# A change to a kernel

A Trainium2 kernel in raw Bass. Each change is traced through the code before it is run; then its result is given, and at the end why.

## The inputs

From the reference program:

~~~python
D_MODEL = 1024
BATCH = 1
SEQ = 256
DEPTH = 2
N_MIXERS = 2
D_FF = 2816
HG_HEADS = 8
HG_KEY = D_MODEL // HG_HEADS
HG_VAL = D_MODEL // HG_HEADS
HG_CHUNK = 64
FOX_HEADS = 16
FOX_HEAD_DIM = D_MODEL // FOX_HEADS
Q_BLOCK = 128
N_HG_LAYERS = (DEPTH + 1) // 2
N_FOX_LAYERS = DEPTH // 2
EPS = 1e-6
MASK_VALUE = -1e30
MIN_GATE = 1e-30
N_A_LAYERS = DEPTH // 2
N_B_LAYERS = DEPTH - N_A_LAYERS
CONV_WIDTH = 3
N_HEADS = 16
N_KV_GROUPS = 4
HEADS_PER_GROUP = N_HEADS // N_KV_GROUPS
HEAD_DIM = D_MODEL // N_HEADS
N_BRANCH = 3
CMP_BLOCK = 32
CMP_STRIDE = 16
CMP_HIDDEN = 2 * HEAD_DIM
SLC_BLOCK = 64
N_SELECT = 16
WINDOW = 512
N_BUCKETS = 32
MAX_EXACT = N_BUCKETS // 2
MAX_DISTANCE = 4096
NEG = -1e30
BIG = 1e30
_drawn_inputs = setup_inputs
def setup_inputs(seed=0):
    out = dict(first_inputs(seed))
    for name, value in second_inputs(seed + 1).items():
        if name != "x":
            out[name + "_2"] = value
    return out
def setup_inputs(seed=0):
    import zlib
    import numpy as np
    out = dict(_drawn_inputs(seed))
    spreads = {}
    factors = {'fox_q_norm_g': 5.418,
     'fox_k_norm_g': 6.003,
     'ffn1_norm_2': 5.656,
     'ffn2_norm_2': 8.0,
     'attn_q_norm_2': 8.0,
     'kv_norm_2': 8.0,
     'k_norm_2': 8.0,
     'cmp_pe_k_2': 8.0,
     'cmp_pe_v_2': 27.456,
     'rel_bias_2': 4.354}
    for name, (base, spread) in spreads.items():
        noise = np.random.default_rng([zlib.crc32(name.encode()), seed]).standard_normal(out[name].shape)
        drawn = base * np.exp(spread * noise) if base else spread * noise
        out[name] = __import__('jax').numpy.asarray(drawn.astype(out[name].dtype))
    for name, factor in factors.items():
        out[name] = (out[name] * factor).astype(out[name].dtype)
    return out
~~~

## The kernel

This version passes the check below. Parts that the changes do not touch are left out, as marked.

~~~python
from contextlib import ExitStack
import numpy as np
import concourse.bass as bass
import concourse.mybir as mybir
from concourse.alu_op_type import AluOpType as ALU
ACT = mybir.ActivationFunctionType
AX = mybir.AxisListType
F32 = mybir.dt.float32
F32R = mybir.dt.float32r
I32 = mybir.dt.int32
P = 128
D = 1024
# ... lines 13 to 42 left out
STAGES = ["ffn", "hgrn", "ffn", "ffn", "fox", "ffn", "ffn", "conv", "ffn", "kv", "ffn", "nsa", "ffn"]
# ... lines 44 to 49 left out
U = [0, 1, 3, 4, 5, 7, 8, 9, 11, 12, 13, 14, 16]
U_HGRN_O, U_FOX_O, U_CONV_Z, U_NSA_O = 2, 6, 10, 15
X = [0, 1, 2, 3, 4, 5, 6, 7, 8, None, 9, 10, 11]
DIAG = {S_HGRN: 0, S_FOX: 1, S_CONV: 2, S_KV: 3, S_NSA: 4}
GAIN = {S_HGRN: G_NORM + 8, S_FOX: G_NORM + 32, S_CONV: G_MIX, S_KV: G_KV, S_NSA: G_MIX + 8}
# ... lines 55 to 61 stand in the diff
    while c < NCH:
        paired = c in PAIRED.get(f, ())
        out.append(("S" if paired else "N", c))
        c += 2 if paired else 1
    return out
B11, B21, T2, T1, T3, B22, T4 = range(7)
A_S1, A_S2, A_S3, A_S4 = range(4)
def _count_operands():
    first, before, used, products = [], [], [], 0
    starts = {N0[S_FFN[f]] + c for f, c in PAIRS}
    for n in range(N_ALL + 1):
        first.append(len(used))
        before.append(products)
# ... lines 75 to 80 left out
    return first, before, used
OPN, PDN, USED = _count_operands()
T3_BY_POOL = [p for p, (f, c) in enumerate(PAIRS) if c != PAIRED[f][0] or f in (2, 4)]
# ... lines 84 to 103 left out
w_hi w_lo prod wo_hi wo_lo second acc narrow_mm
turned scaled xt_hi xt_lo squares ms root rstd diag x_new
# ... lines 106 to 117 left out
b11_in b12_in b21_in b22_in t3_in st_add st_t3 sa_raw ss_hi ss_lo st_cp st_c masks_in
own_act own_dve own_pool
""".split()
class Queue:
    def __init__(self, eng, own=None):
        self.e, self.own, self.n, self.met = eng, own, 0, {}
    def wait_ge(self, sem, value):
        if value > self.met.get(sem.name, 0):
            self.e.wait_ge(sem, value)
            self.met[sem.name] = value
# ... lines 128 to 131 left out
class Memory:
# ... lines 133 to 181 left out
    def area(self, at, *shape, parts=P):
        n = int(np.prod(shape))
# ... lines 184 to 189 left out
    def piece(self, tile, n, half, k=None):
        w, at = self.source[n][1], (OPN[n] + half) % 4
        if k is None:
# ... lines 193 to 196 left out
    def pair_views(self):
        self.up0, self.sa1, self.p1s = self.area(0, CW), self.area(CW, CW), self.area(14336, CW)
# ... lines 199 to 202 left out
        self.silu0 = self.silu_[:].rearrange("p a b -> p (a b)")
# ... lines 204 to 207 left out
    def scaled_x(self, s, t):
        return self.xg0 if t == 0 and S_FFN.index(s) in PAIRED else self.xg
    def h_of(self, f, c, t):
        for a in PAIRED.get(f, ()):
# ... lines 212 to 222 left out
        at = 13312
# ... lines 224 to 323 left out
def sp_program(g, sp):
    plain = [n for n in range(N_ALL) if n not in PAIR_CHUNKS]
    def chunk(i):
        if i == len(plain):
            return
        src, w = g.source[plain[i]]
        for half in range(2):
            if i:
                sp.wait_ge(g.w_lo, 4 * (OPN[plain[i - 1]] + half) + 4)
            for to, view in src(half):
                sp.e.dma_start(to(g.raw[:, half, :, 0:w]), view).then_inc((g.landed0, g.landed1)[half], 16)
    def out(m, dst, src):
        sp.wait_ge(g.wo_lo, 2 * m)
        sp.e.dma_start(dst, src).then_inc(g.landed_out, 16)
    weights = ffn_weights(g.t)
    def block(p, i):
        f, c = PAIRS[p]
        v = weights[f][0].rearrange("(k p) (g n) -> p k g n", p=P, g=2)
        if p:
            op = OPN[N0[S_FFN[PAIRS[p - 1][0]]] + PAIRS[p - 1][1]]
            sp.wait_ge(g.w_lo, 4 * (op + (T1, T3, T4, B22)[i]) + 4)
            sp.wait_ge(g.st_add, 3 * p)
        sp.e.dma_start(g.blocks[i], v[:, i // 2 * 4:i // 2 * 4 + 4, i % 2, c * FC:(c + 2) * FC]).then_inc(
            (g.b11_in, g.b12_in, g.b21_in, g.b22_in)[i], 16)
# ... lines 348 to 352 left out
    chunk(0)
    f, i, p = 0, 0, 0
    for s, kind in enumerate(STAGES):
        if kind == "ffn":
            w_out = weights[f][1].rearrange("(c k p) n -> c p k n", p=P, k=FC // P)
            def w_out_chunk(c):
                if f == 7 and c == 0:
# ... lines 360 to 393 stand in the diff
                    if next_pair_early(p):
                        for which in (0, 1, 3, 2):
                            block(p + 1, which)
# ... lines 397 to 402 stand in the diff
            f += 1
            continue
        if kind in ("fox", "nsa"):
            w, c0, wd, m = ((g.t["fox_w_in"][0], 4 * D, FOX_HEADS, M_FOX) if kind == "fox" else
                            (g.t["attn_w_q_2"][0], D, 3 * NSA_HEADS, M_NSA))
            out(m, g.narrow(g.raw_out, wd), w[:, c0:c0 + wd].rearrange("(k p) n -> p k n", p=P))
        for c in range(CHUNKS[kind]):
            i += 1
            chunk(i)
    o = g.t["out"].rearrange("o (t p) d -> p (o t) d", p=P)
    for t in range(NT):
        for half in range(2):
            cols = slice(half * CW, (half + 1) * CW)
            sp.wait_ge(g.x_new, 4 * X[-1] + 2 * t + half + 1)
            sp.e.dma_start(o[:, t, cols], g.x[:, t, cols]).then_inc(g.stored, 16)
    sp.wait_ge(g.stored, 64)
def conv_z(split):
    return split[:].rearrange("p a b -> p (a b)").rearrange("p (k n) -> p k n", k=KT)
def pe_product(g, pe, n, t, out, u, w=CW, feature_major=False, slot=None, both=False):
# ... lines 422 to 446 left out
    last.then_inc(g.prod, 1)
def act_split(g, act, n, half, k=None):
# ... lines 449 to 451 left out
    if OPN[n] + half >= 4:
        act.wait_ge(g.prod, USED[OPN[n] + half - 4])
    w = g.source[n][1]
    raw = g.raw[:, half, :, 0:w] if k is None else g.raw[:, half, k, 0:w]
    act.e.activation(g.piece(g.wh, n, half, k), raw, ACT.Copy).then_inc(g.w_hi, 4 if k is None else 1)
def dve_split(g, dve, n, half, k=None):
    if n == N_ALL:
        return
    dve.wait_ge(g.w_hi, 4 * (OPN[n] + half) + (4 if k is None else k + 1))
    w = g.source[n][1]
    raw = g.raw[:, half, :, 0:w] if k is None else g.raw[:, half, k, 0:w]
    dve.e.tensor_tensor(g.piece(g.wl, n, half, k), raw, g.piece(g.wh, n, half, k).bitcast(F32),
                        ALU.subtract).then_inc(g.w_lo, 4 if k is None else 1)
def elementwise_chunk(g, q, split, n, read, slot=None, by_tile=False, between=None):
    for t in range(2):
# ... lines 467 to 475 left out
        read(t)
def x_tile(g, t, k):
    return g.x[:, t, k * P:(k + 1) * P]
def pe_wait_x(g, pe, s, t, half):
    before = s - 2 if s > 0 and STAGES[s - 1] == "kv" else s - 1
    if s == 0:
        pe.wait_ge((g.x_in0, g.x_in1)[t], 16)
    elif STAGES[before] == "ffn":
        pe.wait_ge(g.x_new, 4 * X[before] + 2 * t + half + 1)
    else:
        pe.wait_ge(g.x_new, 4 * X[before] + 2 * half + t + 1)
def act_wait_x(g, act, s, t, half):
    before = s - 2 if s > 0 and STAGES[s - 1] == "kv" else s - 1
    if s == 0:
        act.wait_ge((g.x_in0, g.x_in1)[t], 16)
    elif STAGES[before] == "ffn":
        act.wait_ge(g.x_new, 4 * X[before] + 2 * t + half + 1)
    else:
        act.wait_ge(g.x_new, 4 * X[before] + 2 * half + t + 1)
# ... lines 495 to 518 left out
def act_high(g, act, s, t, half):
    act.wait_ge(g.scaled, 4 * S_FFN.index(s) + 2 * t + half + 1)
    act.wait_ge(g.prod, PDN[N0[s]] - (1 if s == S_FFN[6] and t == 0 else 0))
    act.e.activation(g.xt_hi_[:, 4 * half:4 * half + 4, t * P:(t + 1) * P],
                     g.scaled_x(s, t)[:, half, :].rearrange("p (k n) -> p k n", k=4), ACT.Copy).then_inc(g.xt_hi, 4)
def dve_scaled(g, dve, s, t, half, gain):
# ... lines 525 to 527 left out
    dve.wait_ge(g.ss_lo, 4 * len([f for f in PAIRED if S_FFN[f] < s]))
# ... lines 529 to 549 left out
def act_mixer_turn_x(g, act, s):
# ... lines 551 to 554 left out
    act.wait_ge(g.prod, PDN[N0[s]])
# ... lines 556 to 571 left out
def dve_ms(g, dve, s, t):
    dve.wait_ge(g.squares, 4 * R[s] + 2 * t + 2)
    dve.e.tensor_scalar(g.sums[:, t, 2:3], g.sums[:, t, 0:1], 1.0 / D, EPS, ALU.mult, ALU.add).then_inc(g.ms, 1)
# ... lines 575 to 604 left out
def act_turn_o(g, act, u, n, t, half):
    act.wait_ge(g.turned, 4 * turned_before(u) + 2 * t + half + 1)
    act.wait_ge(g.prod, PDN[n] + t + 1)
# ... lines 608 to 614 left out
def early_tile(j, turn):
    if j in (KT + 4, KT + 6):
        turn((j - KT - 4) // 2)
def pe_out(g, pe, s, u, n, both=False, free=None, late_tile=None):
    for c in range(2):
        for t in range(NT):
            if c:
                pe.wait_ge(g.x_new, 4 * X[s] + t + 1)
# ... lines 623 to 629 left out
def dve_out(g, dve, s, n):
    for c in range(2):
        def read(t):
            cols = slice(c * CW, (c + 1) * CW)
            dve.wait_ge(g.prod, PDN[n + c] + t + 1)
            dve.e.tensor_tensor(g.x[:, t, cols], g.bank[t][:], g.x[:, t, cols], ALU.add).then_inc(g.x_new, 1)
        elementwise_chunk(g, dve, dve_split, n + c, read)
def pe_pair(g, pe, f, p, turn, second, q, pending):
    s, c = S_FFN[f], PAIRS[p][1]
    n, u, j = N0[S_FFN[f]] + c, U[S_FFN[f]], list(PAIRED).index(f)
    x = lambda half, t: tuple(v[:, 4 * half:4 * half + 4, t * P:(t + 1) * P] for v in (g.xt_hi_, g.xt_lo_))
    a, y, z = g.bank[0], g.bank[1], g.tr[1]
    def product(bank, of_x, i):
        op = OPN[n] + i
        pe.wait_ge(g.w_lo, 4 * op + 4)
        hi, lo = of_x
        wh, wl, mm = g.wh[:, op % 4], g.wl[:, op % 4], pe.e.matmul
        for k in range(KT // 2):
            mm(bank[:], hi[:, k], wh[:, k], start=k == 0, stop=False)
            mm(bank[:], hi[:, k], wl[:, k], start=False, stop=False)
# ... lines 650 to 656 stand in the diff
    product(z, x(0, 0), B11)
# ... lines 658 to 667 stand in the diff
    product(a, summed(A_S4), B22)
    pe.wait_ge(g.st_c, 7 * p + 3)
    product(z, x(1, 1), T4)
    second(q)
def pe_ffn(g, pe, f, slot=None, chunks=1):
# ... lines 673 to 676 left out
    def turn(c):
        if c == 0 and f == 0:
            pe.wait_ge(g.other_gains, 1)
        if c in PAIRED.get(f, ()):
            pe.wait_ge(g.h, 22 * f + 2 * c + 4)
        for t in range(NT):
            pe.wait_ge(g.h, 22 * f + 2 * c + t + 1)
        pe.wait_ge(g.ht_lo, 12 * f + c)
        for i in range(FC // P):
            for t in range(NT):
                at = i * NT + t
                ins = pe.e.transpose(g.tr[0][:, at * P:(at + 1) * P], g.h_of(f, c, t)[:, i * P:(i + 1) * P], g.ident[:])
        ins.then_inc(g.h_turned, 1)
    def second(c):
        if c == 0 and f == 5:
            pe.wait_ge(g.kv_rows, 1)
        elif c == 0 and f == 6:
            pe.wait_ge(g.kv_gelu, 2)
            pe.wait_ge(g.kv_vc, 1)
            pe.wait_ge(g.kv_kc, 1)
            pe.wait_ge(g.kv_vcb, 2)
        pe.wait_ge(g.ht_lo, 12 * f + c + 1)
        pe.wait_ge(g.wo_lo, 2 * m_of(f, c) + 2)
        for t in range(NT):
            for half in range(2):
                a, cols = 2 * t + half, slice(half * CW, (half + 1) * CW)
                for i in range(FC // P):
                    at = i * NT + t
                    mm, o = pe.e.matmul, g.accs[a][:]
                    mm(o, g.hth[:, at, :], g.oh[:, i, cols], start=(c == 0 and i == 0), stop=False)
                    mm(o, g.hth[:, at, :], g.ol[:, i, cols], start=False, stop=False)
                    ins = mm(o, g.htl[:, at, :], g.oh[:, i, cols], start=False, stop=False)
        ins.then_inc(g.second, 2)
    before, pending, all_units = None, None, units(f)
    for at, (form, c) in enumerate(all_units):
        after = all_units[at + 1][0] if at + 1 < len(all_units) else None
        if form == "S":
            pe_pair(g, pe, f, PAIRS.index((f, c)), turn, second, c - 1, pending)
            before, pending = form, None
            continue
        slot_c = (lambda j, c=c: slot(2 * KT * c + j)) if slot and c < chunks else None
        if before == "S" and after is None:
            turn(c - 2)
        for t in range(NT):
            if slot_c:
                slot_c(t * KT)
            if before == "S":
                pe.wait_ge(g.st_c, 7 * PAIRS.index((f, c - 2)) + 6 - t)
# ... lines 725 to 727 left out
            if t == 0 and c:
                if before == "S" and after is None:
                    second(c - 2)
                    turn(c - 1)
                elif before == "S":
                    turn(c - 2)
                else:
                    if pending is not None:
                        second(pending)
                    turn(c - 1)
        if before == "S" and after is None:
            pending = None
        elif before == "S":
            second(c - 2)
            turn(c - 1)
            pending = c - 1
        elif after == "S":
            pending = c - 1
        elif 0 < c < NCH - 1:
            second(c - 1)
            pending = None
        before = form
    for c in (NCH - 2, NCH - 1):
        for i in range(FC // P):
# ... lines 752 to 766 left out
            if c == NCH - 1:
                continue
            ins.then_inc(g.second, 1)
# ... lines 770 to 779 left out
def act_block(g, act, p, i):
    f, c = PAIRS[p]
    op = OPN[N0[S_FFN[f]] + c] + i
    if i in (B11, B21, B22):
        act.wait_ge({B11: g.b11_in, B21: g.b21_in, B22: g.b22_in}[i], 16 * (p + 1))
    elif i == T3:
        wait_t3(g, act, p)
    else:
        act.wait_ge(g.st_add, 3 * p + {T2: 1, T4: 2, T1: 3}[i])
    act.wait_ge(g.prod, USED[op - 4])
    act.e.activation(g.wh[:, op % 4], g.block_of(i), ACT.Copy).then_inc(g.w_hi, 4)
def dve_block(g, dve, p, i):
    f, c = PAIRS[p]
    op = OPN[N0[S_FFN[f]] + c] + i
    dve.wait_ge(g.w_hi, 4 * op + 4)
    dve.e.tensor_tensor(g.wl[:, op % 4], g.block_of(i), g.wh[:, op % 4].bitcast(F32), ALU.subtract).then_inc(g.w_lo, 4)
def dve_block_sum(g, dve, p, i):
# ... lines 797 to 799 left out
    if i == T3:
# ... lines 801 to 804 left out
        dve.e.tensor_tensor(b12, b12, b22, ALU.add).then_inc(g.st_t3, 1)
    elif i == T2:
        wait_t3(g, dve, p)
        dve.wait_ge(g.w_lo, 4 * (op + B11) + 4)
        dve.e.tensor_tensor(b11, b11, b12, ALU.add).then_inc(g.st_add, 1)
    elif i == T4:
        dve.wait_ge(g.w_lo, 4 * (op + B21) + 4)
        dve.wait_ge(g.st_add, 3 * p + 1)
        dve.e.tensor_tensor(b21, b21, b11, ALU.add).then_inc(g.st_add, 1)
    else:
        dve.wait_ge(g.b22_in, 16 * (p + 1))
        dve.wait_ge(g.w_lo, 4 * (op + T2) + 4)
        dve.wait_ge(g.st_add, 3 * p + 2)
        dve.e.tensor_tensor(b11, b11, b22, ALU.subtract).then_inc(g.st_add, 1)
def pool_pairs(g, pool, f):
    w = ffn_weights(g.t)[f][0].rearrange("(k p) (g n) -> p k g n", p=P, g=2)
    for p, (owner, c) in enumerate(PAIRS):
        if owner == f and p in T3_BY_POOL:
            pool.wait_ge(g.b12_in, 16 * (p + 1))
# ... lines 824 to 835 stand in the diff
    s, j = S_FFN[f], list(PAIRED).index(f)
    a11, a12, a21, a22 = g.xg0[:, 0, :], g.xg0[:, 1, :], g.xg[:, 0, :], g.xg[:, 1, :]
    dve.wait_ge(g.scaled, 4 * f + 4)
    dve.wait_ge(g.xt_lo, 16 * U[s] + 16)
    if i == A_S1:
        dve.wait_ge(g.ss_lo, 4 * j)
        dve.e.tensor_tensor(g.sa1, a22, a21, ALU.subtract).then_inc(g.sa_raw, 1)
    elif i == A_S2:
        dve.wait_ge(g.sa_raw, 4 * j + 1)
        dve.e.scalar_tensor_tensor(a22, g.sa1, -1.0, a11, ALU.mult, ALU.subtract).then_inc(g.sa_raw, 1)
    elif i == A_S3:
        dve.wait_ge(g.sa_raw, 4 * j + 2)
        dve.e.tensor_tensor(a21, a11, a21, ALU.subtract).then_inc(g.sa_raw, 1)
    else:
        dve.wait_ge(g.sa_raw, 4 * j + 3)
        dve.e.scalar_tensor_tensor(a12, a12, -1.0, a22, ALU.mult, ALU.subtract).then_inc(g.sa_raw, 1)
def act_ffn(g, act, f, slot=None, first=None, loads=None, chunks=1):
# ... lines 853 to 861 left out
    def used_out(c):
        if c:
            act.wait_ge(g.second, 20 * f + 2 * c)
# ... lines 865 to 867 left out
    def turn(c):
        act.wait_ge(g.h_turned, 12 * f + c + 1)
        used_out(c)
        act.e.activation(g.hth[:], g.tr[0][:].rearrange("p (i n) -> p i n", n=P), ACT.Copy).then_inc(g.ht_hi, 1)
    def weights_out(c):
        act.wait_ge(g.landed_out, 16 * (m_of(f, c) + 1))
        used_out(c)
        act.e.activation(g.oh[:], g.raw_out[:], ACT.Copy).then_inc(g.wo_hi, 2)
# ... lines 876 to 888 stand in the diff
        act.e.activation(g.silu0, g.silu0, ACT.Silu, scale=g.rstd_[:, 0:1]).then_inc(g.silu, 2)
        act_block(g, act, p, B22)
        act_block(g, act, p, T4)
        act_split(g, act, n + 2, 0)
        turn(q)
        weights_out(q)
        act_split(g, act, n + 2, 1)
        act.wait_ge(g.st_c, 7 * p + 7)
# ... lines 897 to 899 left out
        act.e.activation(g.sq[:], g.p1s, ACT.Silu, scale=g.rstd_[:, 1:2]).then_inc(g.silu, 2)
    before, pending, all_units = None, None, units(f)
    for at, (form, c) in enumerate(all_units):
        after = all_units[at + 1][0] if at + 1 < len(all_units) else None
        def read(t):
            act.wait_ge(g.prod, PDN[n0 + c] + t + 1)
            act.wait_ge(g.rstd, 2 * R[s] + t + 1)
            act.wait_ge(g.h, 22 * f + 2 * (c - 1) + t + 1 + (before == "S" and t == 0))
            act.e.activation(g.silu_[:, t, :], g.bank[t][:, 0:FC], ACT.Silu,
                             scale=g.rstd_[:, t:t + 1]).then_inc(g.silu, 1)
        def beside(j):
            slot(2 * KT * c + j)
            if c and j == 1:
                weights_out(c - 1)
        slot_c = beside if slot and c < chunks else None
        if form == "S":
            pair(PAIRS.index((f, c)), c - 1, pending)
            pending = None
# ... lines 918 to 935 stand in the diff
            if after is None and before == "S":
                turn(c - 2)
                weights_out(c - 2)
            elif before == "S":
                weights_out(c - 2)
            else:
                turn(pending)
                weights_out(pending)
            act_split(g, act, n0 + c + 1, 0)
            read(0)
            if after is not None and before == "S":
                turn(c - 2)
                pending = c - 1
            else:
                turn(c - 1)
                weights_out(c - 1)
                pending = None
            act_split(g, act, n0 + c + 1, 1)
            read(1)
        else:
            if c and not slot_c:
                weights_out(c - 1)
            elementwise_chunk(g, act, act_split, n0 + c, read, slot_c, by_tile=bool(slot_c),
                              between=(lambda: turn(c - 1)) if c else None)
        before = form
    c = NCH - 1
    for i in range(FC // P):
        act.wait_ge(g.second, 20 * f + 18 + i + 1)
# ... lines 964 to 968 left out
def dve_ffn(g, dve, f, slot=None, first=None, chunks=1):
# ... lines 970 to 976 left out
    def turn(c):
        dve.wait_ge(g.ht_hi, 12 * f + c + 1)
        dve.e.tensor_tensor(g.htl[:], g.tr[0][:].rearrange("p (i n) -> p i n", n=P), g.hth[:].bitcast(F32),
                            ALU.subtract).then_inc(g.ht_lo, 1)
    def weights_out(c):
        dve.wait_ge(g.wo_hi, 2 * m_of(f, c) + 2)
        dve.e.tensor_tensor(g.ol[:], g.raw_out[:], g.oh[:].bitcast(F32), ALU.subtract).then_inc(g.wo_lo, 2)
# ... lines 984 to 1002 stand in the diff
        dve.wait_ge(g.h_turned, 12 * f + (0 if first_one else PAIRS[p - 1][1] + 2))
        dve.e.tensor_tensor(g.up0, z[:], g.p1s, ALU.add).then_inc(g.st_c, 1)
        dve_block(g, dve, p, T4)
        dve_split(g, dve, n + 2, 0)
        turn(q)
        weights_out(q)
        dve.wait_ge(g.prod, PDN[n] + 5)
        dve.wait_ge(g.st_c, 7 * p + 3)
        dve.e.scalar_tensor_tensor(g.up1, y[:], -1.0, g.up0, ALU.mult, ALU.subtract).then_inc(g.st_c, 1)
        dve.e.tensor_tensor(g.p1s, y[:], g.p1s, ALU.add).then_inc(g.st_c, 1)
        dve_split(g, dve, n + 2, 1)
        dve.wait_ge(g.prod, PDN[n] + 6)
        dve.wait_ge(g.st_c, 7 * p + 4)
        dve.e.scalar_tensor_tensor(g.up0, a[:], -1.0, g.up0, ALU.mult, ALU.subtract).then_inc(g.st_c, 1)
        dve.wait_ge(g.silu, 22 * f + 2 * c + 2)
        dve.wait_ge(g.st_c, 7 * p + 6)
        dve.wait_ge(g.rstd, 2 * R[s] + 2)
        dve.e.scalar_tensor_tensor(g.up0, g.up0, g.rstd_[:, 0:1], g.silu0, ALU.mult, ALU.mult).then_inc(g.h, 2)
        dve.wait_ge(g.prod, PDN[n] + 7)
        dve.e.tensor_tensor(g.p1s, z[:], g.p1s, ALU.add).then_inc(g.st_c, 1)
        dve.wait_ge(g.silu, 22 * f + 2 * c + 4)
        dve.e.scalar_tensor_tensor(g.up1, g.up1, g.rstd_[:, 1:2], g.sq[:], ALU.mult, ALU.mult).then_inc(g.h, 2)
    before, pending, all_units = None, None, units(f)
    for at, (form, c) in enumerate(all_units):
        after = all_units[at + 1][0] if at + 1 < len(all_units) else None
        def read(t):
            dve.wait_ge(g.silu, 22 * f + 2 * c + t + 1)
            dve.wait_ge(g.h_turned, 12 * f + (c - 2 if before == "S" else c))
            dve.wait_ge(g.rstd, 2 * R[s] + t + 1)
            dve.e.scalar_tensor_tensor(g.h_[:, t, :], g.bank[t][:, FC:2 * FC], g.rstd_[:, t:t + 1], g.silu_[:, t, :],
                                       ALU.mult, ALU.mult).then_inc(g.h, 1)
        def beside(j):
            slot(2 * KT * c + j)
            if c and j == 1:
                weights_out(c - 1)
        slot_c = beside if slot and c < chunks else None
        if form == "S":
            pair(PAIRS.index((f, c)), c - 1, pending)
            pending = None
# ... lines 1042 to 1065 stand in the diff
                turn(c - 2)
                weights_out(c - 2)
            elif before == "S":
                weights_out(c - 2)
            else:
                turn(pending)
                weights_out(pending)
            dve_split(g, dve, n0 + c + 1, 0)
            read(0)
            if after is not None and before == "S":
                turn(c - 2)
                pending = c - 1
            else:
                turn(c - 1)
                weights_out(c - 1)
                pending = None
            dve_split(g, dve, n0 + c + 1, 1)
            read(1)
# ... lines 1084 to 1094 stand in the diff
        dve.wait_ge(g.wo_hi, 2 * m_of(f, c) + i + 1)
        dve.e.tensor_tensor(g.ol[:, i], g.raw_out[:, i], g.oh[:, i].bitcast(F32), ALU.subtract).then_inc(g.wo_lo, 1)
        dve.wait_ge(g.ht_hi, 12 * f + c + i + 1)
        pair_ = slice(i * NT, (i + 1) * NT)
        dve.e.tensor_tensor(g.htl[:, pair_], g.tr[i][:, 0:T].rearrange("p (i n) -> p i n", n=P),
                            g.hth[:, pair_].bitcast(F32), ALU.subtract).then_inc(g.ht_lo, 1)
    for t in range(NT):
        for half in range(2):
            cols, a = slice(half * CW, (half + 1) * CW), 2 * t + half
            dve.wait_ge(g.acc, 4 * f + a + 1)
            dve.e.scalar_tensor_tensor(g.x[:, t, cols], g.accs[a][:], 0.5, g.x[:, t, cols], ALU.mult,
                                       ALU.add).then_inc(g.x_new, 1)
def pool_conv(g, pool):
    for i in range(4):
        pool.wait_ge(g.x_new, 4 * X[S_CONV - 1] + i + 1)
# ... lines 1110 to 1124 left out
def act_conv(g, act):
# ... lines 1126 to 1130 left out
    for c in range(6):
        def read(t):
            if c < 2:
                n = 2 * c + t
                act.wait_ge(g.prod, PDN[n0 + c] + t + 1)
                act.e.activation(g.cv_uu[:, 2 * n:2 * n + 2, 2:], g.bank[t][:].rearrange("p (f n) -> p f n", f=2),
                                 ACT.Copy).then_inc(g.cv_c, 1)
            elif c >= 4 and (c, t) != (4, 0):
                z_high(2 * (c - 4) + t - 1)
        elementwise_chunk(g, act, act_split, n0 + c, read)
    z_high(3)
    act_out(g, act, n0 + 6)
def dve_conv(g, dve):
# ... lines 1144 to 1150 left out
    for c in range(6):
        def read(t):
            n = 2 * (c % 2) + t
            pair, banked = slice(2 * n, 2 * n + 2), g.bank[t][:].rearrange("p (f n) -> p f n", f=2)
            if c in (2, 3):
                dve.wait_ge(g.prod, PDN[n0 + c] + t + 1)
# ... lines 1157 to 1160 left out
                for k in range(2 * n, 2 * n + 2):
# ... lines 1162 to 1164 left out
                    at = dve.step(dve.e.scalar_tensor_tensor(y[:, k], u[:, k, 1:T + 1], tap[1], y[:, k], ALU.mult, ALU.add))
                    dve.wait_ge(g.own_dve, at)
                    dve.e.scalar_tensor_tensor(y[:, k], u[:, k, 2:T + 2], tap[2], y[:, k], ALU.mult,
                                               ALU.add).then_inc(g.cv_y, 1)
            elif c in (4, 5):
                dve.wait_ge(g.prod, PDN[n0 + c] + t + 1)
# ... lines 1171 to 1174 left out
        elementwise_chunk(g, dve, dve_split, n0 + c, read)
    z_low(3)
    dve_out(g, dve, S_CONV, n0 + 6)
def pool_hgrn(g, pool):
    pool.wait_ge(g.h_turned, PAIRED[0][-1] + 2)
# ... lines 1180 to 1260 left out
def act_hgrn(g, act):
# ... lines 1262 to 1293 left out
    for c in range(8):
        def read(t):
            i = c % 2
            n = 2 * i + t
            act.wait_ge(g.prod, PDN[n0 + c] + t + 1)
            src = g.bank[t][:].rearrange("p (f n) -> p f n", f=2)
            if c < 2:
                act.e.activation(g.prods[1][:, 2 * n:2 * n + 2], src, ACT.Sigmoid).then_inc(g.hg_sig, 1)
                act.e.activation(g.hg_kk[:, 2 * n:2 * n + 2], src, ACT.Sigmoid, scale=-1.0).then_inc(g.hg_sig, 1)
            elif c < 4:
                act.e.activation(g.hg_qq[:, 2 * n:2 * n + 2], src, ACT.Silu).then_inc(g.hg_silu, 1)
            elif c < 6:
                act.e.activation(g.hg_vv[:, t, i * CW:(i + 1) * CW], g.bank[t][:], ACT.Copy).then_inc(g.hg_v, 1)
            else:
                act.e.activation(g.hg_gate[:, t, i * CW:(i + 1) * CW].rearrange("p (h d) -> p h d", h=4),
                                 g.bank[t][:].rearrange("p (h d) -> p h d", h=4), ACT.Silu).then_inc(g.hg_silu_g, 1)
        elementwise_chunk(g, act, act_split, n0 + c, read, (lambda j: beside(c, j)) if c >= 4 else None,
# ... lines 1311 to 1314 left out
def dve_hgrn(g, dve):
# ... lines 1316 to 1356 left out
    def values(grp, t):
        a = 2 * grp + t
        dve.wait_ge(g.hg_sq, a + 1)
        dve.e.tensor_reduce(sums[:, 4 * a:4 * a + 4], g.sq[:].rearrange("p (h d) -> p h d", h=4), AX.X,
                            ALU.add).then_inc(g.hg_rec, 1)
    def roots():
        dve.wait_ge(g.hg_rec, 4)
        at = dve.step(dve.e.tensor_scalar(ms, sums, 1.0 / P, EPS, ALU.mult, ALU.add))
# ... lines 1365 to 1386 left out
    for c in range(8):
        def read(t):
            i = c % 2
            n = 2 * i + t
            if c < 2:
                dve.wait_ge(g.lower_bound, 1)
                f_ = prods[1][:, 2 * n:2 * n + 2]
                for f in range(2):
                    h = 2 * n + f
                    lb, om = g.lbs[:, 0, h:h + 1], g.lbs[:, 1, h:h + 1]
                    dve.wait_ge(g.hg_sig, 2 * n + 1)
                    at = dve.step(dve.e.tensor_scalar(prods[1][:, h], prods[1][:, h], om, lb, ALU.mult, ALU.add))
                    dve.wait_ge(g.hg_sig, 2 * n + 2)
                    dve.e.tensor_scalar(kk[:, h], kk[:, h], om, None, ALU.mult).then_inc(g.hg_k, 1)
                dve.wait_ge(g.own_dve, at)
                dve.e.tensor_scalar(f_, f_, MIN_GATE, None, ALU.max).then_inc(g.hg_f, 1)
            elif c == 7:
                if t == 0:
                    gate(0, 0)
                gate(1, t)
        elementwise_chunk(g, dve, dve_split, n0 + c, read, (lambda j: beside(c, j)) if c >= 4 else None,
# ... lines 1408 to 1434 left out
def dve_head_squares(g, dve, j, heads):
# ... lines 1436 to 1438 left out
    dve.wait_ge(g.own_dve, dve.step(dve.e.tensor_reduce(
        ss, g.sq[:, 0:heads * DH].rearrange("p (h d) -> p h d", h=heads), AX.X, ALU.add)))
    dve.wait_ge(g.own_dve, dve.step(dve.e.tensor_scalar(ms, ss, 1.0 / DH, EPS, ALU.mult, ALU.add)))
# ... lines 1442 to 1455 left out
def fx_parts(i, stack, scores, turn, values):
    time, half = i // 2, i % 2
    for do, lag in ((values, 5), (turn, 4)) if half == 0 else ((scores, 2), (stack, 0)):
# ... lines 1459 to 1468 left out
def act_fox_loads(g, act):
    for i in range(4):
        act.wait_ge(g.x_new, 4 * X[S_FFN[2]] + i + 1)
# ... lines 1472 to 1475 left out
def pool_fox(g, pool):
    for i in range(4):
        pool.wait_ge(g.x_new, 4 * X[S_FFN[2]] + i + 1)
    pool.e.memset(g.fx_ones, 1.0).then_inc(g.fx_set, 1)
def pe_fox(g, pe):
# ... lines 1481 to 1527 left out
        for at in range(0, 3 * P, P):
# ... lines 1529 to 1542 left out
    def beside(c, j):
        i = fx_part(c, j)
        if i is not None:
# ... lines 1546 to 1574 left out
def act_fox(g, act):
# ... lines 1576 to 1596 left out
    for c in range(4):
        def read(t):
            j = 2 * c + t
            if j:
                act_head_root(g, act, J_FOX + j - 1, 8)
            act.wait_ge(g.prod, PDN[n0 + c] + t + 1)
            act_head_squares(g, act, J_FOX + j, fx_first(g, c, t)[:], 8)
            if j == 2:
                zeros()
            elif j == 4:
                forget()
            elif j == 6:
                sums_high()
        elementwise_chunk(g, act, act_split, n0 + c, read)
# ... lines 1611 to 1620 left out
        at = 0 if h % 2 else T
# ... lines 1622 to 1638 left out
    def beside(c, j):
        i = fx_part(c, j)
        if i is not None:
# ... lines 1642 to 1648 left out
    for c in range(4, 8):
        def read(t):
            i, bank = c % 2, fx_bank(g, 2 * (c - 4) + t)[:]
            act.wait_ge(g.prod, PDN[n0 + c] + t + 1)
            if c < 6:
                act.e.activation(g.fx_vv[:, t, i * CW:(i + 1) * CW], bank, ACT.Copy).then_inc(g.fx_v, 1)
            else:
                act.e.activation(g.fx_gate[:, t, i * CW:(i + 1) * CW], bank,
                                 ACT.Copy if (c, t) == (6, 0) else ACT.Sigmoid).then_inc(g.fx_g, 1)
# ... lines 1658 to 1661 left out
def dve_fox(g, dve):
# ... lines 1663 to 1668 left out
    dve.e.tensor_tensor(g.fx_pick, g.ident[:, 0:H], g.ident[:, DH:DH + H], ALU.add).then_inc(g.fx_select, 1)
    z, e = g.fx_zz, g.fx_e
    def sums():
# ... lines 1672 to 1677 left out
        dve.e.tensor_tensor_scan(g.fx_nc[0:H], g.fx_ones[0:H], z, 0.0, ALU.mult, ALU.add).then_inc(g.fx_nct, 1)
# ... lines 1679 to 1690 left out
    for c in range(4):
        def read(t):
            j = 2 * c + t
            if j:
                scale(j - 1)
            if j == 4:
                dve.wait_ge(g.narrow_mm, 1)
                dve.wait_ge(g.arena_in, 32)
                dve.e.tensor_scalar(z, g.accs[0][0:H, 0:T], g.fx_bf, None, ALU.add).then_inc(g.fx_z, 1)
            dve_head_squares(g, dve, J_FOX + j, 8)
            if j == 5:
                sums()
            elif j == 7:
                sums_low()
# ... lines 1705 to 1715 left out
        at = 0 if h % 2 else T
# ... lines 1717 to 1754 left out
    for c in range(4, 8):
        def read(t):
            if c == 7:
                gate(t, 1)
# ... lines 1759 to 1762 left out
def pool_kv(g, pool):
    t = g.t
    for i in range(4):
        pool.wait_ge(g.x_new, 4 * X[S_FFN[5] - 1] + i + 1)
# ... lines 1767 to 1776 left out
    for kv, w in enumerate((t["cmp_w1_k_2"], t["cmp_w1_v_2"])):
        pool.wait_ge(g.prod, PDN[N0[S_FFN[5]] + 3 + kv])
# ... lines 1779 to 1785 left out
def pool_positions(g, pool):
    pool.wait_ge(g.compress_in, 16 * 4)
    pool.wait_ge(g.other_gains, 1)
    for q in range(16):
        o = g.pe_w1[q % 2]
        col = g.gains[:, G_PE + 2 * q:G_PE + 2 * q + 2].unsqueeze(2).to_broadcast([P, 2, P])
        at = pool.step(pool.e.tensor_tensor(o, g.w1[:, 2 * q:2 * q + 2], col, ALU.mult))
        pool.wait_ge(g.own_pool, at)
        if q == 0:
            at = pool.step(pool.e.tensor_tensor(g.pe_sum, o[:, 0], o[:, 1], ALU.add))
# ... lines 1796 to 1868 left out
def act_kv(g, act):
    n0 = N0[S_KV]
    act_mixer_turn_x(g, act, S_KV)
    for c in range(3):
        def read(t):
            j = 2 * (c - 1) + t
            if c == 0:
                act.wait_ge(g.prod, PDN[n0] + t + 1)
# ... lines 1877 to 1888 left out
            act.wait_ge(g.prod, PDN[n0 + c] + t + 1)
# ... lines 1890 to 1893 left out
def dve_kv(g, dve):
    n0 = N0[S_KV]
    dve_mixer_turn_x(g, dve, S_KV)
    for c in range(3):
        def read(t):
            j = 2 * (c - 1) + t
            if c == 0:
                return
            if j == 2:
                for half in range(2):
                    dve_scaled(g, dve, S_FFN[6], 0, half, FFN_GAIN[6])
            if j == 3:
                for half in range(2):
                    dve_low(g, dve, S_FFN[6], 0, half)
            dve_head_squares(g, dve, J_KV + j, GROUPS)
            if j == 3:
                for half in range(2):
                    dve_scaled(g, dve, S_FFN[6], 1, half, FFN_GAIN[6])
            if j >= 2:
                dve.wait_ge(g.hr_turned, j - 1)
            dve_head_scale(g, dve, J_KV + j, g.bank[t][:, 0:GROUPS * DH], GROUPS, [g.dup[:, t, :, i, :] for i in range(2)])
# ... lines 1915 to 1975 left out
def dve_compress_slot(g, dve, j):
    n = NC_CMP
    if j == 21:
# ... lines 1979 to 1983 left out
        dve.wait_ge(g.own_dve, dve.step(dve.e.tensor_scalar(ms, ss, 1.0 / DH, EPS, ALU.mult, ALU.add)))
# ... lines 1985 to 2007 left out
    at = time - lag
# ... lines 2009 to 2043 left out
def pe_nsa(g, pe):
# ... lines 2045 to 2050 left out
    def query(a, t, k, bank):
# ... lines 2052 to 2057 left out
        if (t, k) == (1, KT - 1):
            ins.then_inc(g.prod, 1)
# ... lines 2060 to 2105 left out
    def turn(h):
        for t in range(NT):
            pe.wait_ge(g.ns_exp, 2 * h + t + 1)
            pe.wait_ge(g.ns_pt, 2 * (h - 1) + t + 1)
            if h == 0:
                pe.wait_ge(g.ns_gates, 1)
            if h >= 8:
                pe.wait_ge(g.ns_cpt, 1)
            n = (t + 1) * P
            for br in range(2):
                for b in range(t + 1):
                    ins = pe.e.transpose(turned[t][:, br * n + b * P:br * n + (b + 1) * P],
                                         g.ns_p[h % 2][t][:, br, b * P:(b + 1) * P], g.ident[:])
            ins.then_inc(g.ns_turned, 1)
# ... lines 2120 to 2164 left out
    def out_k(i, k):
# ... lines 2166 to 2173 left out
        if k == KT - 1:
            ins.then_inc(g.prod, 1)
# ... lines 2176 to 2206 left out
def act_nsa(g, act):
# ... lines 2208 to 2211 left out
    def heads(j, bank):
        act.wait_ge(g.prod, PDN[n0] + j + 1)
# ... lines 2214 to 2244 left out
    def turn(h):
        for t in range(NT):
            act.wait_ge(g.ns_turned, 2 * h + t + 1)
            act.wait_ge(g.ns_pv, h)
            act.e.activation(g.ns_pt_[t].rearrange("p b n -> p (b n)"), (g.tr[0], g.accs[2])[t][:, 0:2 * (t + 1) * P],
                             ACT.Copy).then_inc(g.ns_pt, 1)
# ... lines 2251 to 2257 left out
    def turn_o(half, banks):
        for t in range(NT):
            act.wait_ge(g.turned, 4 * turned_before(U_NSA_O) + 2 * half + t + 1)
            act.wait_ge(g.prod, PDN[n0 + 1] + 2)
# ... lines 2262 to 2294 left out
def dve_nsa(g, dve):
# ... lines 2296 to 2326 left out
    def scores(h):
        for t in range(NT):
# ... lines 2329 to 2332 left out
            for br in range(2):
                dve.e.tensor_tensor_reduce(s[:, br], g.accs[t][:, br * n:(br + 1) * n], g.tb[:, h, T - n:T], -1.0, -NEG,
                                           ALU.add, ALU.min, g.ns_nm[:, t, br, h:h + 1]).then_inc(g.ns_s, 1)
# ... lines 2336 to 2338 left out
        dve.e.tensor_tensor(g.ns_c[:, :, h % 8, :], g.accs[0][:, T:T + NT * NB_CMP].rearrange("p (t n) -> p t n", t=NT),
                            g.cb[:, :, h], ALU.add).then_inc(g.ns_csc, 1)
# ... lines 2341 to 2350 left out
    def c_softmax(half):
        mx = g.ns_cmax
        dve.wait_ge(g.ns_csc, 8 * half + 8)
        dve.wait_ge(g.own_dve, dve.step(dve.e.tensor_reduce(mx, g.ns_c, AX.X, ALU.max)))
        dve.e.tensor_tensor(g.ns_c, g.ns_c, mx.unsqueeze(3).to_broadcast([P, NT, 8, NB_CMP]),
                            ALU.subtract).then_inc(g.ns_csub, 1)
    def c_gates(half):
        sm, hs = g.ns_csum, slice(8 * half, 8 * half + 8)
        dve.wait_ge(g.ns_cexp, half + 1)
        dve.wait_ge(g.own_dve, dve.step(dve.e.tensor_reduce(sm, g.ns_c, AX.X, ALU.add)))
        dve.wait_ge(g.own_dve, dve.step(dve.e.reciprocal(sm, sm)))
        for t in range(NT):
            at = dve.step(dve.e.scalar_tensor_tensor(sm[:, t], sm[:, t], g.rowmask[:, t:t + 1], gates[:, t, hs, 0],
# ... lines 2364 to 2367 left out
    def c_values(h0, h1, banks):
        dve.wait_ge(g.ns_o, h1)
        for t in range(NT):
            cols = tmp[:, t, h0 * DH:h1 * DH]
            dve.wait_ge(g.ns_cpv, 2 * (h0 // 8) + t + 1)
            dve.e.tensor_tensor(cols, banks[t][:, h0 % 8 * DH:((h1 - 1) % 8 + 1) * DH], cols, ALU.add).then_inc(g.ns_co, 1)
# ... lines 2374 to 2410 left out
    def add(i, bank):
        c, t = i // 2, i % 2
        cols = slice(c * CW, (c + 1) * CW)
        dve.wait_ge(g.prod, PDN[n0 + 2] + i + 1)
        dve.e.tensor_tensor(g.x[:, t, cols], bank[:], g.x[:, t, cols], ALU.add).then_inc(g.x_new, 1)
# ... lines 2416 to 2420 left out
def pool_nsa(g, pool):
    pool.wait_ge(g.kv_cb, NT)
    for h in range(NSA_HEADS):
        ob = g.ob[:, h % 2]
        pool.wait_ge(g.ns_ob, h + 1)
        pool.e.tensor_tensor(g.ns_tmp[:, :, h * DH:(h + 1) * DH], ob[:, :, 0, :], ob[:, :, 1, :],
                             ALU.add).then_inc(g.ns_o, 1)
# ... lines 2428 to 2478 left out
def dve_gains_slot(g, dve, j):
    if j == 15:
# ... lines 2481 to 2489 left out
        dve.e.tensor_scalar(om, lb, -1.0, 1.0, ALU.mult, ALU.add).then_inc(g.lower_bound, 1)
# ... lines 2491 to 2617 left out
~~~

## The check

Each version is built for the chip and then run in the instruction-level simulator with its race detector on. The run must end, and the outputs must be finite and agree with the reference within bounds. A version can fail by a data race, a semaphore race, a deadlock, NaN or inf, wrong values, a read of memory that it has not written, or a refusal by the build. The simulator fills memory that was never written with NaN and refuses most reads of bytes that still belong to an earlier tile. The race detector takes semaphore waits and drains, with what follows from them, as order. Queue order serves between TensorE's matmuls and transposes, except in the row-tile case below; on another engine it does not order a compute instruction's write after an earlier compute instruction's read, whatever the distance. It also counts as data races, when nothing orders them, two engines on one PSUM bank and 32-partition quadrant, reads included; two matmuls from different row tiles of one tiling mode into one bank and quadrant; and two Pool instructions in which different Q7 cores both read or both write the same 16 partitions, the cores being counted from each operand's start partition. A wait on an engine's compute instruction covers its earlier compute instructions. Most reads of SBUF or PSUM bytes last written under another tensor's name are refused, padding included.

## Change 1, to the kernel above

~~~diff
--- before.py
+++ after.py
@@ -55,7 +55,7 @@
 BY_K = (S_HGRN, S_CONV, S_KV)
 R = [s - (s > S_KV) for s in range(len(STAGES))]
 M_FOX, M_NSA = 3 * NCH, 7 * NCH + 1
-PAIRED = {f: (2, 5, 8) for f in (0, 1, 2, 3, 4, 7)}
+PAIRED = {f: (2, 5, 8) if f else (4, 7) for f in (0, 1, 2, 3, 4, 7)}
 PAIRS = [(f, c) for f in range(8) for c in PAIRED.get(f, ())]
 def units(f):
     out, c = [], 0
@@ -360,34 +360,10 @@
                     sp.wait_ge(g.ns_turned, 2 * NSA_HEADS)
                 out(m_of(f, c), g.raw_out[:], w_out[c])
             here = p < len(PAIRS) and PAIRS[p][0] == f and not (p and next_pair_early(p - 1))
-            if here:
-                if s:
-                    sp.wait_ge(g.x_new, 4 * X[s - 1] + 1)
-                block(p, 0)
-                block(p, 1)
             todo, all_units = 0, units(f)
             for at, (form, c) in enumerate(all_units):
                 before = all_units[at - 1][0] if at else None
-                after = all_units[at + 1][0] if at + 1 < len(all_units) else None
-                if form == "N":
-                    if before == "S":
-                        i += 1
-                        chunk(i)
-                        w_out_chunk(c - 1)
-                        todo = c
-                        continue
-                    if c == 0 and after == "S":
-                        w_out_chunk(0)
-                        todo = 1
-                    while todo < c:
-                        w_out_chunk(todo)
-                        todo += 1
-                    if c == 0 and here:
-                        block(p, 3)
-                        block(p, 2)
-                    i += 1
-                    chunk(i)
-                else:
+                if form == "S":
                     while todo < c:
                         w_out_chunk(todo)
                         todo += 1
@@ -397,6 +373,27 @@
                     w_out_chunk(c)
                     todo = c + 1
                     p += 1
+                    continue
+                i += 1
+                if before == "S":
+                    chunk(i)
+                    w_out_chunk(c - 1)
+                    todo = c
+                    continue
+                while todo < c:
+                    w_out_chunk(todo)
+                    todo += 1
+                chunk(i)
+                if here and f == 0 and c in (1, 2):
+                    for which in ((0, 1), (3, 2))[c - 1]:
+                        block(p, which)
+                elif c == 0 and 2 in PAIRED.get(f, ()):
+                    w_out_chunk(0)
+                    todo = 1
+                    if here:
+                        sp.wait_ge(g.x_new, 4 * X[s - 1] + 1)
+                        for which in (0, 1, 3, 2):
+                            block(p, which)
             while todo < NCH:
                 w_out_chunk(todo)
                 todo += 1
@@ -650,7 +647,7 @@
             last = mm(bank[:], lo[:, k], wh[:, k], start=False, stop=k == KT // 2 - 1)
         last.then_inc(g.prod, 1)
     def summed(i):
-        pe.wait_ge(g.ss_lo, 4 * j + i + 1)
+        pe.wait_ge(g.ss_lo, 4 * j + (2, 1, 3, 4)[i])
         return g.sah[i], g.sal[i]
     pe.wait_ge(g.xt_lo, 16 * u + 16)
     pe.wait_ge(g.st_c, 7 * p)
@@ -658,10 +655,13 @@
     pe.wait_ge(g.h, 22 * f + 2 * q + 2)
     product(y, x(1, 0), B21)
     turn(q)
+    if c == PAIRED[f][0]:
+        second(pending)
     product(a, summed(A_S2), T2)
     pe.wait_ge(g.st_cp, p + 1)
     product(z, summed(A_S1), T1)
-    second(pending)
+    if c != PAIRED[f][0]:
+        second(pending)
     pe.wait_ge(g.st_c, 7 * p + 1)
     product(y, summed(A_S3), T3)
     pe.wait_ge(g.st_c, 7 * p + 2)
@@ -824,12 +824,12 @@
             pool.e.dma_start(g.blocks[1], w[:, KT // 2:, 1, c * FC:(c + 2) * FC], accum_op=ALU.add).then_inc(g.t3_in, 16)
 def act_x_sum(g, act, f, i):
     j = list(PAIRED).index(f)
-    act.wait_ge(g.sa_raw, 4 * j + i + 1)
+    act.wait_ge(g.sa_raw, 4 * j + 4)
     act.wait_ge(g.prod, PDN[N0[S_FFN[f]]])
     act.e.activation(g.sah[i], g.sa_raw_of(i).rearrange("p (k n) -> p k n", k=KT // 2), ACT.Copy).then_inc(g.ss_hi, 1)
 def dve_x_sum(g, dve, f, i):
     j = list(PAIRED).index(f)
-    dve.wait_ge(g.ss_hi, 4 * j + i + 1)
+    dve.wait_ge(g.ss_hi, 4 * j + (2, 1, 3, 4)[i])
     dve.e.tensor_tensor(g.sal[i], g.sa_raw_of(i).rearrange("p (k n) -> p k n", k=KT // 2), g.sah[i].bitcast(F32),
                         ALU.subtract).then_inc(g.ss_lo, 1)
 def dve_x_add(g, dve, f, i):
@@ -876,13 +876,16 @@
     def pair(p, q, pending):
         c, n = PAIRS[p][1], N0[s] + PAIRS[p][1]
         act_block(g, act, p, T2)
-        turn(pending)
-        weights_out(pending)
-        act_block(g, act, p, T1)
+        if c != PAIRED[f][0]:
+            turn(pending)
+            weights_out(pending)
+            act_block(g, act, p, T1)
         act.wait_ge(g.prod, PDN[n] + 1)
         if p:
             act.wait_ge(g.silu, 22 * PAIRS[p - 1][0] + 2 * PAIRS[p - 1][1] + 4)
         act.e.activation(g.p1s, g.tr[1][:], ACT.Copy).then_inc(g.st_cp, 1)
+        if c == PAIRED[f][0]:
+            act_block(g, act, p, T1)
         act_block(g, act, p, T3)
         act.wait_ge(g.st_c, 7 * p + 1)
         act.wait_ge(g.rstd, 2 * R[s] + 1)
@@ -918,18 +921,23 @@
         elif after == "S":
             p = PAIRS.index((f, c + 1))
             act_block(g, act, p, B11)
-            if pending is not None:
+            if before == "S":
+                weights_out(c - 2)
+                act_block(g, act, p, B21)
+                read(0)
+                turn(c - 2)
+            elif c + 1 == PAIRED[f][0]:
+                weights_out(c - 1)
+                read(0)
+                act_block(g, act, p, B21)
+                turn(c - 1)
+                for i in (A_S2, A_S1, A_S3, A_S4):
+                    act_x_sum(g, act, f, i)
+            else:
                 turn(pending)
                 weights_out(pending)
-            elif before == "S":
-                weights_out(c - 2)
-            act_block(g, act, p, B21)
-            read(0)
-            if before == "S":
-                turn(c - 2)
-            if c == PAIRED[f][0] - 1:
-                for i in range(4):
-                    act_x_sum(g, act, f, i)
+                act_block(g, act, p, B21)
+                read(0)
             read(1)
             pending = c - 1
         elif pending is not None or before == "S":
@@ -984,19 +992,32 @@
     def pair(p, q, pending):
         c, n, first_one = PAIRS[p][1], N0[s] + PAIRS[p][1], PAIRS[p][1] == PAIRED[f][0]
         a, y, z = g.bank[0], g.bank[1], g.tr[1]
+        def gate0():
+            dve.wait_ge(g.prod, PDN[n] + 2)
+            dve.wait_ge(g.st_cp, p + 1)
+            dve.wait_ge(g.h, 22 * f + 2 * q + 2)
+            dve.e.tensor_tensor(g.silu0, y[:], g.p1s, ALU.add).then_inc(g.st_c, 1)
         dve_block(g, dve, p, T2)
-        dve_block_sum(g, dve, p, T1)
-        turn(pending)
-        weights_out(pending)
-        dve_block(g, dve, p, T1)
-        dve.wait_ge(g.prod, PDN[n] + 2)
-        dve.wait_ge(g.st_cp, p + 1)
-        dve.wait_ge(g.h, 22 * f + 2 * q + 2)
-        dve.e.tensor_tensor(g.silu0, y[:], g.p1s, ALU.add).then_inc(g.st_c, 1)
+        if first_one:
+            dve_x_sum(g, dve, f, A_S2)
+            dve_block_sum(g, dve, p, T4)
+            gate0()
+            dve_block_sum(g, dve, p, T1)
+            dve_x_sum(g, dve, f, A_S1)
+            dve_block(g, dve, p, T1)
+            dve_x_sum(g, dve, f, A_S3)
+        else:
+            dve_block_sum(g, dve, p, T1)
+            turn(pending)
+            weights_out(pending)
+            dve_block(g, dve, p, T1)
+            gate0()
         dve_block(g, dve, p, T3)
         dve.wait_ge(g.prod, PDN[n] + 3)
         dve.wait_ge(g.st_c, 7 * p + 1)
         dve.e.tensor_tensor(g.p1s, a[:], g.p1s, ALU.add).then_inc(g.st_c, 1)
+        if first_one:
+            dve_x_sum(g, dve, f, A_S4)
         dve_block(g, dve, p, B22)
         dve.wait_ge(g.prod, PDN[n] + 4)
         dve.wait_ge(g.st_c, 7 * p + 2)
@@ -1042,24 +1063,30 @@
         elif after == "S":
             p = PAIRS.index((f, c + 1))
             dve_block(g, dve, p, B11)
-            if pending is not None:
-                turn(pending)
-                weights_out(pending)
-            dve_block_sum(g, dve, p, T3)
-            dve_block_sum(g, dve, p, T2)
-            dve_block(g, dve, p, B21)
-            if before == "S":
-                weights_out(c - 2)
-                dve_block_sum(g, dve, p, T4)
-                turn(c - 2)
+            if c + 1 == PAIRED[f][0]:
+                weights_out(c - 1)
                 read(0)
+                dve_block(g, dve, p, B21)
+                turn(c - 1)
+                dve_block_sum(g, dve, p, T3)
+                read(1)
+                dve_block_sum(g, dve, p, T2)
             else:
-                read(0)
-                dve_block_sum(g, dve, p, T4)
-            if c == PAIRED[f][0] - 1:
-                for i in range(4):
-                    dve_x_sum(g, dve, f, i)
-            read(1)
+                if before != "S":
+                    turn(pending)
+                    weights_out(pending)
+                dve_block_sum(g, dve, p, T3)
+                dve_block_sum(g, dve, p, T2)
+                dve_block(g, dve, p, B21)
+                if before == "S":
+                    weights_out(c - 2)
+                    dve_block_sum(g, dve, p, T4)
+                    turn(c - 2)
+                    read(0)
+                else:
+                    read(0)
+                    dve_block_sum(g, dve, p, T4)
+                read(1)
             pending = c - 1
         elif pending is not None or before == "S":
             if after is None and before == "S":
@@ -1084,11 +1111,11 @@
         else:
             if c and not slot_c:
                 weights_out(c - 1)
+            if c == 0 and f in PAIRED:
+                for i in (A_S1, A_S2, A_S3, A_S4):
+                    dve_x_add(g, dve, f, i)
             elementwise_chunk(g, dve, dve_split, n0 + c, read, slot_c, by_tile=bool(slot_c),
                               between=(lambda: turn(c - 1)) if c else None)
-            if c == 0 and f in PAIRED:
-                for i in range(4):
-                    dve_x_add(g, dve, f, i)
         before = form
     c = NCH - 1
     for i in range(FC // P):
~~~

### Trace

1. Hunks in order.
- `PAIRED[0]` becomes (4, 7); the other FFNs keep (2, 5, 8). `PAIRS`, `OPN`, `PDN`, `USED` and the plain-chunk order follow.
- SP: the DMAs into `g.blocks` move after chunk 0, or to chunks 1 and 2 when f is 0. The `w_out_chunk` order changes (`landed_out`).
- PE: `summed` takes a new `ss_lo` map, and `second(pending)` moves ahead of T2 in a first pair.
- `act_x_sum` waits for all four `sa_raw`; `dve_x_sum` gets a matching `ss_hi` map.
- ACT pair: `turn`/`weights_out(pending)` leave the first pair, and T1 goes after the `p1s` copy. ACT's chunk before a pair is reordered.
- DVE pair: `gate0`, the x sums and the T4 sum are interleaved. DVE's chunk before a pair is reordered.
- `dve_x_add` moves ahead of chunk 0's `elementwise_chunk`.

2. Units. Counts such as `22 * f + 2 * c` give NCH = 11. For f = 0 the units are N0 N1 N2 N3 S4 N6 S7 N9 N10. For the other paired FFNs they are N0 N1 S2 N4 S5 N7 S8 N10. So f = 0 has three plain chunks in a row before its pair, and an N9 that follows a pair but is not last.

3. Is N9 then N10 handled on every engine? PE at N9 runs `turn(7)` between its tiles, then `second(7)`, `turn(8)`, pending = 8. At N10, after tile 0, it runs `second(8)`, `turn(9)`. ACT at N9 runs `weights_out(7)`, split, `read(0)`, `turn(7)`, pending 8, split, `read(1)`. At N10 it runs `turn(8)`, `weights_out(8)`, split, `read(0)`, `turn(9)`, `weights_out(9)`. DVE mirrors this. PE's `turn(9)` needs `ht_lo` 9, given by DVE's `turn(8)`, which precedes DVE's `read(0)` wait for `h_turned` 10. There is no cycle. DVE's N9 read waits `h_turned` 7, that is chunk 6, the last user of `h_`. The counts close.

4. SP for f = 0. N0 issues chunk 1. N1 issues `w_out_chunk(0)`, chunk 2, blocks 0 and 1. N2 issues `w_out_chunk(1)`, which waits for `weights_out(0)` in N1, then chunk 3, blocks 3 and 2. N3 issues `w_out_chunk(2)` and the next plain chunk, 6, after chunk 3's split in N2. S4 issues `w_out_chunk(3)`. ACT's B11 is asked for only in N3. Block 0 of p = 0 has no wait, and previously it was loaded even earlier, so the destination was already free. S7 then issues `w_out_chunk(6)` and (7); N9 issues chunk 10 and `w_out_chunk(8)`. The body of `next_pair_early` is left out.

5. SP for another f with `here`. N0 issues chunk 1, `w_out_chunk(0)`, then waits `4 * X[s - 1] + 1` and issues blocks 0, 1, 3, 2. ACT's `weights_out(0)` in N1 finds its load issued. N1 adds chunk 4, which waits for chunk 1's split. S2 issues `w_out_chunk(1)` after wo_lo from N1. The removed `x_new` wait has come back before the same blocks. For f = 7, `w_out_chunk(0)` waits on `ns_turned`, which needs none of these blocks.

6. Do the semaphore maps agree? ACT makes S2, S1, S3, S4, so `ss_hi` reaches 4j+1 with S2 and 4j+2 with S1; A_S1 is 0 and A_S2 is 1, so (2, 1, 3, 4)[i] is right. DVE's order is also S2, S1, S3, S4, so PE's T2 waits 4j+1, T1 4j+2, T3 4j+3, B22 4j+4. Each is the producer it reads. `sa_raw` stays in its S1..S4 order on one engine, each wait being on the step before.

7. First pair, f = 1, c = 2: can gate0 and T1 wait on each other? ACT: T2, `p1s` copy after prod +1, then T1 after `st_add` 3p+3. DVE: T2 split, S2 low, T4 sum (`st_add` 3p+2), gate0 after prod +2 and `st_cp`, then T1 sum (3p+3). PE reaches prod +2 on B11 and B21, both split in N1. Nothing in gate0 needs T1, and the copy now precedes ACT's T1. PE then does `turn(q)` and `second(pending)`; `ht_lo` and `wo_lo` for chunk 0 came in N1. T2 has S2 and its split. T1 has `st_cp`, S1 and its split. DVE then handles S3, T3, waits prod +3 (T2), adds, and gives S4 before B22 is split. PE's B22 comes after T3, so S4 arrives. No wait closes a loop.

8. Does the operand order still hold? ACT's `w_hi` order is B11, B21, T2, T1, T3, B22, T4, and DVE's `w_lo` order is the same. T2 overwrites the slot of chunk N's half 0, and `USED[op - 4]` covers both of its tiles. The T1 sum waits for T2's split and the T4 sum. The `st_add` order T2, T4, T1 is unchanged. gate0 is still the first of seven `st_c` increments.

9. N before a first pair, c = 1. ACT: B11, `weights_out(0)`, `read(0)`, B21, `turn(0)`, x sums, `read(1)`. DVE: B11, `weights_out(0)`, `read(0)`, B21, `turn(0)`, T3 sum, `read(1)`, T2 sum. DVE's `read(0)` waits `h_turned` c, raised by PE between its tiles without help from either read. For c = 3 of f = 0, `used_out(2)` wants `second(1)`, which PE ran in N2. `hth` is refilled for q only after `second` reaches 2q, and PE's early `second(pending)` supplies that.

10. Does the early x add overwrite something still read? It waits `xt_lo` 16U+16; the low halves follow the high ones, so ACT's reads of `xg` and `xg0` are over. `sa1` at `area(CW, CW)` is now written before chunk 0; an `xt_lo` that covers all of x implies the previous stage's `x_new`. If `up1` shares `sa1`, its write waits prod +5, beyond T1, hence after S1's low part was read. Whether `first` or a chunk-0 slot produces part of `xt_lo`, which would block the wait, lies in lines left out; the printed special case for a late tile is `S_FFN[6]`, and f = 6 is not paired. The gains slots of f = 0 are also left out.

11. DVE order. The Trainium skill's Vector engine page says consecutive operations without a semaphore do not make a read after a write safe. Each new DVE neighbour reads through a semaphore: S-low through `ss_hi` after `sa_raw` 4, gate0 through `st_cp`, the T1 sum through `st_add`. PSUM: gate0 reads `bank[1]` after prod +2, while PE's next writes go to `tr[0]`, `accs`, `bank[0]`, and to `tr[1]` only after `st_cp`; T3 into `bank[1]` waits `st_c` 7p+1. Bank sharing closes.

12. `pool_hgrn` waits `PAIRED[0][-1] + 2` = 9, that is chunks 0 to 8 turned, which includes both halves of pair (7, 8). It follows the table.

13. Weighing: the riskiest new access is the x add ahead of chunk 0, closed by `dve.wait_ge(g.xt_lo, 16 * U[s] + 16)`, with hidden helpers as the remaining risk. The forecast is a pass.

Verdict before the run: it passes the check (chance of passing: 77 in 100).

### Result

The version passed the check.

## Why change 1 passed

A near version deadlocked:

~~~text
DeadlockException: Deadlock detected!
simulate(): machine quiescent with 5 timeline(s) still parked — deadlock:
  Core 0: ACT waits for DVE, DVE waits for ACT.
  Core 0: ACT is stuck at I-1183 (EventSemaphore, just before kernel.py:790): st_add (Sem245) is 2 and must be >= 3. DVE I-4047 (TensorTensor, kernel.py:818) would add 1, but comes 3 instructions after I-4043, where DVE is stuck; 48 more instructions would add to it.
  Core 0: DVE is stuck at I-4043 (EventSemaphore, just before kernel.py:997): st_cp (Sem250) is 0 and must be >= 1. ACT I-1186 (Activation, kernel.py:886) would add 1, but comes 2 instructions after I-1183, where ACT is stuck; 16 more instructions would add to it.
[cut]
~~~

From that version to this one:

~~~diff
--- before.py
+++ after.py
@@ -880,9 +880,11 @@
             turn(pending)
             weights_out(pending)
-        act_block(g, act, p, T1)
+            act_block(g, act, p, T1)
         act.wait_ge(g.prod, PDN[n] + 1)
         if p:
             act.wait_ge(g.silu, 22 * PAIRS[p - 1][0] + 2 * PAIRS[p - 1][1] + 4)
         act.e.activation(g.p1s, g.tr[1][:], ACT.Copy).then_inc(g.st_cp, 1)
+        if c == PAIRED[f][0]:
+            act_block(g, act, p, T1)
         act_block(g, act, p, T3)
         act.wait_ge(g.st_c, 7 * p + 1)
~~~

The riskiest place is the first pair, where DVE now runs `gate0()` ahead of `dve_block_sum(g, dve, p, T1)`. `gate0` waits `g.st_cp, p + 1`, which only ACT's copy of `g.tr[1]` into `g.p1s` raises. ACT's `act_block(g, act, p, T1)` waits `st_add` 3p + 3, which only that T1 sum completes. The copy must therefore come before T1 on ACT. The guarded `act_block(g, act, p, T1)` after the copy ensures this when `c == PAIRED[f][0]`.

The near version kept T1 ahead of the copy for every pair. Its message shows the cycle at p = 0. ACT sits at `st_add` 2, needing 3: the T2 and T4 sums are done. DVE sits at `st_cp` 0, needing 1. DVE I-4047, the missing sum, comes after I-4043; ACT I-1186, the missing copy, comes after I-1183.

In later pairs, as in the earlier kernel, T1 may precede the copy because DVE makes the T1 sum before the gate.

The rule comes from the code and is confirmed by the message: each engine runs its queue in order, so two waits whose increments lie behind each other never end. The near version on a chip: not run.

The trace in hindsight. The forecast was right. Step 7 decided it: "Nothing in gate0 needs T1, and the copy now precedes ACT's T1" is exactly the order whose loss deadlocked the near version. Recounted, one statement is false: step 2 counts three plain chunks in a row before the first pair of f = 0, while its own list, N0 N1 N2 N3, has four; no later step rests on that count. Step 4 leaves the body of `next_pair_early` unseen, step 8 takes the `USED` values from lines left out, and step 10 guesses that `up1` may share `sa1` and leaves open what a chunk-0 slot or `first` supplies to `xt_lo`. The pass settles for the simulator that the early `dve_x_add` does not block and that no race is reported there; it does not show which memory `up1` uses.

To carry over. When an operand's sum is moved behind a step that waits on another engine, check that the other engine raises that wait's semaphore before it waits for the sum, separately for each branch of the schedule.
